# A change to a kernel

A Trainium2 kernel in Tile. Each change is traced through the code before it is run; then its result is given, and at the end why.

## The inputs

From the reference program:

~~~python
D_MODEL = 2048
BATCH = 1
SEQ = 256
DEPTH = 2
N_RET_HEADS = 8
RET_HEAD_DIM = 128
RET_WIDTH = N_RET_HEADS * RET_HEAD_DIM
N_MLA_HEADS = 8
MLA_NOPE_DIM = 128
MLA_ROPE_DIM = 64
MLA_QK_DIM = MLA_NOPE_DIM + MLA_ROPE_DIM
MLA_V_DIM = 128
MLA_Q_RANK = 512
MLA_KV_RANK = 512
MLA_WIDTH = N_MLA_HEADS * MLA_V_DIM
MIX_WIDTH_A = RET_WIDTH + MLA_WIDTH
SPLIT_A = (RET_WIDTH, 2 * RET_WIDTH, 3 * RET_WIDTH,
           3 * RET_WIDTH + MLA_Q_RANK,
           3 * RET_WIDTH + MLA_Q_RANK + MLA_KV_RANK,
           3 * RET_WIDTH + MLA_Q_RANK + MLA_KV_RANK + MLA_ROPE_DIM)
IN_WIDTH_A = SPLIT_A[-1] + MIX_WIDTH_A
CONV_WIDTH = D_MODEL
CONV_KERNEL = 31
IN_WIDTH_C = 3 * CONV_WIDTH
CHUNK = 128
Q_BLOCK = 128
ROPE_BASE = 10000.0
EPS = 1e-6
N_EVEN = (DEPTH + 1) // 2
N_ODD = DEPTH // 2
kernel_name = 'hybrid_retention_mla_conformer'
_drawn_inputs = setup_inputs
def setup_inputs(seed: int = 0) -> dict:
    key = jax.random.key(seed)
    ks = jax.random.split(key, 24)
    f32 = jnp.float32
    def nrm(k, shape, scale):
        return jax.random.normal(k, shape, f32) * scale
    def gain(k, shape):
        return 1.0 + 0.02 * jax.random.normal(k, shape, f32)
    x = jax.random.normal(ks[0], (BATCH, SEQ, D_MODEL), f32)
    offs = jax.random.randint(ks[1], (BATCH, 1), 0, 1024, dtype=jnp.int32)
    positions = offs + jnp.arange(SEQ, dtype=jnp.int32)[None, :]
    E, O = N_EVEN, N_ODD
    return {
        'x': x,
        'positions': positions,
        'a_norm_g': gain(ks[2], (E, D_MODEL)),
        'a_w_in': nrm(ks[3], (E, D_MODEL, IN_WIDTH_A), D_MODEL ** -0.5),
        'a_q_a_norm_g': gain(ks[4], (E, MLA_Q_RANK)),
        'a_w_q_b': nrm(ks[5], (E, MLA_Q_RANK, N_MLA_HEADS * MLA_QK_DIM), MLA_Q_RANK ** -0.5),
        'a_kv_a_norm_g': gain(ks[6], (E, MLA_KV_RANK)),
        'a_w_kv_b': nrm(ks[7], (E, MLA_KV_RANK, N_MLA_HEADS * (MLA_NOPE_DIM + MLA_V_DIM)), MLA_KV_RANK ** -0.5),
        'a_q_norm_g': gain(ks[8], (E, MLA_QK_DIM)),
        'a_k_norm_g': gain(ks[9], (E, MLA_QK_DIM)),
        'a_ret_norm_g': gain(ks[10], (E, RET_WIDTH)),
        'a_w_out': nrm(ks[11], (E, MIX_WIDTH_A, D_MODEL), MIX_WIDTH_A ** -0.5),
        'c_norm_g': gain(ks[12], (O, D_MODEL)),
        'c_w_in': nrm(ks[13], (O, D_MODEL, IN_WIDTH_C), D_MODEL ** -0.5),
        'c_conv_w': nrm(ks[14], (O, CONV_KERNEL, CONV_WIDTH), CONV_KERNEL ** -0.5),
        'c_conv_b': 0.02 * jax.random.normal(ks[15], (O, CONV_WIDTH), f32),
        'c_ln_g': gain(ks[16], (O, CONV_WIDTH)),
        'c_ln_b': 0.02 * jax.random.normal(ks[17], (O, CONV_WIDTH), f32),
        'c_w_out': nrm(ks[18], (O, CONV_WIDTH, D_MODEL), CONV_WIDTH ** -0.5),
    }
def setup_inputs(seed=0):
    import zlib
    import numpy as np
    out = dict(_drawn_inputs(seed))
    spreads = {}
    factors = {'a_norm_g': 3.225,
     'a_q_a_norm_g': 8.0,
     'a_kv_a_norm_g': 8.0,
     'a_q_norm_g': 8.0,
     'a_k_norm_g': 8.0,
     'a_ret_norm_g': 20.629,
     'c_norm_g': 6.096,
     'c_conv_b': 11.728,
     'c_ln_g': 26.868,
     'c_ln_b': 26.642}
    for name, (base, spread) in spreads.items():
        noise = np.random.default_rng([zlib.crc32(name.encode()), seed]).standard_normal(out[name].shape)
        drawn = base * np.exp(spread * noise) if base else spread * noise
        out[name] = __import__('jax').numpy.asarray(drawn.astype(out[name].dtype))
    for name, factor in factors.items():
        out[name] = (out[name] * factor).astype(out[name].dtype)
    return out
~~~

## The kernel

This version passes the check below. Parts that the changes do not touch are left out, as marked.

~~~python
from contextlib import ExitStack
import concourse.bass as bass
import concourse.bacc as bacc
import concourse.tile as tile
from concourse import mybir
F32 = mybir.dt.float32
F32R = mybir.dt.float32r
I32 = mybir.dt.int32
AF = mybir.ActivationFunctionType
ALU = mybir.AluOpType
AX = mybir.AxisListType
PSUM = bass.MemoryType.PSUM
P = 128
T = 256
D = 2048
KT = D // P
EPS = 1e-6
HEADS = 8
RKS = 4
NOPE = 128
ROPE = 64
QK = NOPE + ROPE
SCALE = QK ** -0.5
TAPS = 31
RVC = 272
TAP_RATE = 8
MAGIC = 12582912.0
TWO_PI = 6.283185307179586
C1 = 6.28125
C2 = 0.0019340515136718750
C3 = TWO_PI - C1 - C2
HALF_PI = 1.5707963267948966
PI_LO = 3.1415925
CA = dict(g=0, invp=16, sgn=17, inv=18)
CA_N = 18 + 32
CB = dict(qa=0, kva=4, ret=8, qn=16, kn=17, cg=18, cb=34, lg=50, lb=66, qr=82, kr=146, cw=210)
CB_1 = 210
CB_N = CB_1 + KT * TAPS
def body(ctx, tc, a):
    nc = tc.nc
    act = nc.scalar.activation
    V = nc.vector
    G = nc.gpsimd
    wpool = ctx.enter_context(tc.tile_pool(name="wpool", bufs=1))
    spool = ctx.enter_context(tc.tile_pool(name="spool", bufs=1))
    cpool = ctx.enter_context(tc.tile_pool(name="cpool", bufs=1))
    tpool = ctx.enter_context(tc.tile_pool(name="tpool", bufs=4))
    mpool = ctx.enter_context(tc.tile_pool(name="mpool", bufs=2))
    psm = ctx.enter_context(tc.tile_pool(name="psm", bufs=4, space=PSUM))
    psx = ctx.enter_context(tc.tile_pool(name="psx", bufs=4, space=PSUM))
    uid = [0]
    def nm(s):
        uid[0] += 1
        return f"{s}_{uid[0]}"
    def slot(i, dt=F32):
        return spool.tile([P, 2048], dt, tag=f"s{i}", name=nm(f"s{i}"))
    def tmp():
        return tpool.tile([P, 512], F32, tag="t", name=nm("t"))
    def small(n=16):
        return mpool.tile([P, n], F32, tag=f"m{n}", name=nm("m"), bufs=12)
    def mmps():
        return psm.tile([P, 512], F32, tag="mm", name=nm("mm"))
    def auxps():
        return psx.tile([P, 512], F32, tag="aux", name=nm("aux"))
    def ts(out, in0, s1, s2, op0, op1, eng=None):
        (eng or V).tensor_scalar(out=out, in0=in0, scalar1=s1, scalar2=s2, op0=op0, op1=op1)
    def tt(out, in0, in1, op, eng=None):
        (eng or V).tensor_tensor(out=out, in0=in0, in1=in1, op=op)
    def stt(out, in0, s, in1, op0, op1):
        V.scalar_tensor_tensor(out=out, in0=in0, scalar=s, in1=in1, op0=op0, op1=op1)
    def two(ap):
        return ap.rearrange("p (a t) -> p a t", a=2)
    def both(ap, n=2):
        return ap.unsqueeze(1).broadcast_to((ap.shape[0], n, ap.shape[1]))
    clock = [0]
    due = []
    def later(n, fn):
        due.append((clock[0] + n, len(due), fn))
    conv_on = [None]
    def tick():
        clock[0] += 1
        if conv_on[0]:
            conv_on[0]()
        while True:
            ready = [e for e in due if e[0] <= clock[0] and e[2] is not None]
            if not ready:
                return
            e = min(ready, key=lambda e: e[:2])
            due[e[1]] = (e[0], e[1], None)
            e[2]()
    def flush():
        while any(e[2] is not None for e in due):
            tick()
    class Stream:
        def __init__(self):
            self.units = []
            self.raw = {}
            self.hl = {}
            self.dma_n = 0
            self.prep_n = 0
        def add(self, ap, eng):
            self.units.append((ap, eng))
            return len(self.units) - 1
        def dma_to(self, u):
            while self.dma_n < min(u + 1, len(self.units)):
                i = self.dma_n
                ap = self.units[i][0]
                n = ap.shape[1]
                r = wpool.tile([P, n], F32, tag="raw", name=nm("raw"), bufs=3)
                nc.sync.dma_start(r[:, :], ap)
                self.raw[i] = r
                self.dma_n += 1
        def prep_to(self, j):
            while self.prep_n < min(j + 1, 2 * len(self.units)):
                i = self.prep_n
                u, h = divmod(i, 2)
                if h == 0:
                    self.dma_to(u + 2)
                ap, eng = self.units[u]
                n = ap.shape[1] // 2
                src = self.raw[u][:, h * n:(h + 1) * n]
                hi = wpool.tile([P, n], F32R, tag="whi", name=nm("whi"), bufs=5)
                lo = wpool.tile([P, n], F32R, tag="wlo", name=nm("wlo"), bufs=5)
                act(hi[:, :], src, AF.Copy)
                tt(lo[:, :], src, hi[:, :].bitcast(F32), ALU.subtract, eng)
                self.hl[i] = (hi, lo)
                self.prep_n += 1
        def half(self, u, h):
            j = 2 * u + h
            tick()
            self.prep_to(j + 4)
            return self.hl.pop(j)
    st = Stream()
    def mm3(ps, l, r, start, stop):
        (lh, ll), (rh, rl) = l, r
        mm = nc.tensor.matmul
        mm(ps, lh, rh, start=start, stop=False, skip_group_check=True)
        mm(ps, lh, rl, start=False, stop=False, skip_group_check=True)
        mm(ps, ll, rh, start=False, stop=stop, skip_group_check=True)
    def rs_chain(out, src, dim):
        n = out.shape[1]
        pn = out.shape[0]
        def t():
            return tmp()[:pn, :n] if n > 16 else small()[:pn, :n]
        v = t()
        ts(v, src, 1.0 / dim, EPS, ALU.mult, ALU.add)
        y = t()
        act(y, v, AF.Ln)
        act(y, y, AF.Exp, scale=-0.5)
        q = t()
        stt(q, y, -0.5, y, ALU.mult, ALU.mult)
        tt(q, q, v, ALU.mult)
        stt(out, q, 1.5, y, ALU.add, ALU.mult)
# ... lines 154 to 156 left out
    u_qk, u_b = {}, {}
    for h in range(HEADS):
        u_qk[h] = [st.add(a["w_in"][4 + 2 * h + i], V) for i in range(2)]
# ... lines 160 to 163 left out
    u_ab = [st.add(a["c_in"][i], G) for i in range(32)]
    u_cg = [st.add(a["c_in"][32 + i], G) for i in range(16)]
    u_co1 = [st.add(a["c_out1"][i], G) for i in range(8)]
    u_co2 = [st.add(a["c_out2"][i], G) for i in range(8)]
    ca = cpool.tile([P, CA_N], F32, name="ca")
    cb = cpool.tile([P, CB_N], F32, name="cb")
    ident = cpool.tile([P, P], F32, name="ident")
    amask = cpool.tile([P, T], F32, name="amask")
    ones = cpool.tile([P, P], F32, name="ones")
# ... lines 173 to 177 left out
    xl = [slot(4, F32R), slot(5, F32R)]
    def kk(tiles, k):
        return tiles[k // 8][:, (k % 8) * T:(k % 8 + 1) * T]
    for q in range(8):
# ... lines 182 to 187 left out
    def x_split(q):
        for k in range(2 * q, 2 * q + 2):
            g = ca[:, k:k + 1]
            act(kk(xh, k), kk(xr, k), AF.Copy, scale=g)
            stt(kk(xl, k), kk(xr, k), g, kk(xh, k).bitcast(F32), ALU.mult, ALU.subtract)
# ... lines 193 to 202 left out
    R = cpool.tile([P, T], F32, tag="R", name="R")
    e0 = cpool.tile([P, 1280], F32, tag="e", name="e0")
    Rt = cpool.tile([P, 2], F32, name="Rt")
    def token_cols(dst, acc, dim):
        ps = auxps()
        for t in range(2):
            nc.tensor.matmul(ps[:, t:t + 1], acc[:, t * P:(t + 1) * P], ones[:, 0:1], start=True, stop=True)
        rs_chain(dst, ps[:, 0:2], dim)
    def bcast_rs(dst, acc, dim):
        n = dst.shape[1]
        ps = auxps()
        nc.tensor.matmul(ps[:, :n], ones[:, :], acc, start=True, stop=True)
        rs_chain(dst, ps[:, :n], dim)
    def kgroup(units, ncols, nk, rhs, hook=None):
        banks = [mmps() for _ in range(ncols // 2)]
        total = len(units) * nk
        k = 0
        for u in units:
            for h in range(2):
                hi, lo = st.half(u, h)
                for i in range(nk // 2):
                    if hook:
                        hook(k)
                    for c in range(ncols):
                        o = (i * ncols + c) * P
                        mm3(banks[c // 2][:, (c % 2) * T:(c % 2 + 1) * T],
                            (hi[:, o:o + P], lo[:, o:o + P]), rhs(k),
                            k == 0 and c % 2 == 0, k == total - 1)
                    k += 1
        return banks
    def col(ps, u, rhs):
        for h in range(2):
            hi, lo = st.half(u, h)
            for i in range(8):
                k = h * 8 + i
                mm3(ps, (hi[:, i * P:(i + 1) * P], lo[:, i * P:(i + 1) * P]), rhs(k), k == 0, k == KT - 1)
    def pair(us, rhs):
        ps = mmps()
        for c in range(2):
            col(ps[:, c * T:(c + 1) * T], us[c], rhs)
        return ps
    def xrhs(k):
        return kk(xh, k), kk(xl, k)
    ch = slot(7, F32R)
    cl = slot(8, F32R)
    rc = cpool.tile([P, 4], F32, name="rc")
    cosR, sinR = e0[:, 0:T], e0[:, T:2 * T]
    rt = e0[:, 512:1024].rearrange("p (w t s d) -> p w t s d", w=2, t=2, s=2)
    krope = e0[:, 1024:1152].rearrange("p (t d) -> p t d", t=2)
    kbase = e0[:, 1152:1280].rearrange("p (t d) -> p t d", t=2)
    x_split(0)
    st.prep_to(1)
    x_split(1)
    def first_hook(k):
        if k % 2 == 0 and k // 2 + 2 < 8:
            x_split(k // 2 + 2)
    cq = kgroup(u_cq, 4, 2, xrhs, first_hook)
    craw = []
    def latent(banks, which):
        base = 1024 * which
        c = craw[0]
        for b in range(2):
            tt(two(c[:, base + 512 * b:base + 512 * b + 512]), two(banks[b][:, :]), both(R[:, :]), ALU.mult)
        s = tmp()
        s2 = tmp()
        act(s[:, :], c[:, base:base + 512], AF.Square)
        act(s2[:, :], c[:, base + 512:base + 1024], AF.Square)
        tt(s[:, :], s[:, :], s2[:, :], ALU.add)
        tt(s[:, 0:T], s[:, 0:T], s[:, T:512], ALU.add)
        later(3, lambda: token_cols(rc[:, 2 * which:2 * which + 2], s, 512))
# ... lines 273 to 277 left out
    def angles():
# ... lines 279 to 281 left out
        V.tensor_scalar(out=ang[:, 0:T], in0=posf[:, 0:T], scalar1=ca[:, CA["invp"]:CA["invp"] + 1], scalar2=None, op0=ALU.mult)
# ... lines 283 to 285 left out
        NA = T + 64
# ... lines 287 to 290 left out
        V.tensor_scalar(out=n_[:, NA:2 * NA], in0=n_[:, NA:2 * NA], scalar1=MAGIC, scalar2=None, op0=ALU.add)
        V.tensor_scalar(out=n_, in0=n_, scalar1=MAGIC, scalar2=None, op0=ALU.subtract)
# ... lines 293 to 296 left out
        V.tensor_scalar(out=red[:, NA:2 * NA], in0=red[:, NA:2 * NA], scalar1=HALF_PI, scalar2=None, op0=ALU.add)
# ... lines 298 to 301 left out
    def rope_tables(sin, cos):
        tt(cosR, cos[:, 0:T], R[:, :], ALU.mult)
        stt(sinR, sin[:, 0:T], ca[:, CA["sgn"]:CA["sgn"] + 1], R[:, :], ALU.mult, ALU.mult)
        for w in range(2):
            g = cb[:, CB["qr"] + 64 * w:CB["qr"] + 64 * w + 64]
            for t in range(2):
                c32, s32 = cos[:, T + 32 * t:T + 32 * t + 32], sin[:, T + 32 * t:T + 32 * t + 32]
                tt(two(rt[:, w, t, 0, :]), two(g), both(c32), ALU.mult)
                stt(rt[:, w, t, 1, 0:32], g[:, 32:64], -1.0, s32, ALU.mult, ALU.mult)
                tt(rt[:, w, t, 1, 32:64], g[:, 0:32], s32, ALU.mult)
    sincos = angles()
    def norm_x():
        bcast_rs(R[:, :], sq[:, 0:T], D)
        token_cols(Rt[:, :], sq, D)
        craw.append(slot(6))
        latent(cq, 0)
        rope_tables(*sincos)
# ... lines 319 to 325 left out
    for c in range(4):
        pst = [mmps(), mmps()]
        for uh in range(2):
            for h in range(2):
                hi, lo = st.half(u_rv[c][uh], h)
                for i in range(4):
# ... lines 332 to 334 left out
                    for t in range(2):
                        tk = slice(t * P, (t + 1) * P)
                        mm3(pst[t][:, :RVC], (rh[:, tk], rl[:, tk]), (hi[:, w], lo[:, w]), k == 0, k == KT - 1)
        for t in range(2):
            n = RVC if c < 3 else 208
            act(vret[:, t * 1024 + c * RVC:t * 1024 + c * RVC + n], pst[t][:, 0:n], AF.Copy, scale=Rt[:, t:t + 1])
            if c == 3:
                act(krope[:, t, :], pst[t][:, 208:272], AF.Copy, scale=Rt[:, t:t + 1])
    ksq = cpool.tile([P, 2], F32, name="ksq")
    for t in range(2):
        m = tmp()
        act(m[:, 128:192], krope[:, t, :], AF.Square, accum_out=ksq[:, t:t + 1])
        tt(m[:, 0:64], krope[:, t, :], rt[:, 1, t, 0, :], ALU.mult)
        tt(m[:, 64:96], krope[:, t, 32:64], rt[:, 1, t, 1, 0:32], ALU.mult)
        tt(m[:, 96:128], krope[:, t, 0:32], rt[:, 1, t, 1, 32:64], ALU.mult)
        tt(kbase[:, t, :], m[:, 0:64], m[:, 64:128], ALU.add)
    retn = slot(13)
    def ret_rope(ps):
        m1 = tmp()
        m2 = tmp()
        tt(two(m1[:, :]), two(ps[:, :]), both(cosR), ALU.mult)
        tt(two(m2[64:128, :]), two(ps[0:64, :]), both(sinR[0:64, :]), ALU.mult)
        tt(two(m2[0:64, :]), two(ps[64:128, :]), both(sinR[64:128, :]), ALU.mult)
        tt(m1[:, :], m1[:, :], m2[:, :], ALU.add)
        return m1
    def ret_scores(h, m1):
        sps = auxps()
        nc.tensor.matmul(sps[:, 0:T], m1[:, T:T + P], m1[:, 0:T], start=True, stop=True)
        nc.tensor.matmul(sps[:, T:T + P], m1[:, T + P:2 * T], m1[:, P:T], start=True, stop=True)
        s = tmp()
        tt(s[:, 0:T], sps[:, 0:T], dmask[:, h * T:(h + 1) * T], ALU.mult)
        tt(s[:, T:T + P], sps[:, T:T + P], dmask[:, h * T:h * T + P], ALU.mult)
        later(2, lambda: ret_out(h, s))
    rbank = [None]
    def ret_out(h, s):
        if h % 2 == 0:
            rbank[0] = auxps()
        rps = rbank[0]
        o = (h % 2) * T
        nc.tensor.matmul(rps[:, o:o + T], vret[:, h * P:(h + 1) * P], s[:, 0:T], start=True, stop=False)
        nc.tensor.matmul(rps[:, o + P:o + T], vret[:, 1024 + h * P:1024 + (h + 1) * P], s[:, T:T + P], start=False, stop=True)
        if h % 2 == 1:
            sqr = tmp()
            act(sqr[:, :], rps[:, :], AF.Square)
            later(1, lambda: ret_norm(h - 1, rps, sqr))
    def ret_norm(h0, rps, sqr):
        rr = tmp()
        bcast_rs(rr[:, :], sqr[:, :], P)
        for i in range(2):
            h = h0 + i
            stt(retn[:, h * T:(h + 1) * T], rps[:, i * T:(i + 1) * T], cb[:, CB["ret"] + h:CB["ret"] + h + 1],
                rr[:, i * T:(i + 1) * T], ALU.mult, ALU.mult)
    vm = slot(11)
    qkr = slot(12)
    qT = slot(14)
    kT = slot(1)
    rT = slot(6)
    def bproj(u, base):
        pst = [mmps(), mmps()]
        for h in range(2):
            hi, lo = st.half(u, h)
            for i in range(2):
                k = 2 * h + i
                w = slice(i * 512, (i + 1) * 512)
                for t in range(2):
                    sl = slice(base + k * T + t * P, base + k * T + (t + 1) * P)
                    mm3(pst[t][:, :], (ch[:, sl], cl[:, sl]), (hi[:, w], lo[:, w]), k == 0, k == 3)
        return pst
    def evac_tok(dst, off, pst, which):
        for t in range(2):
            o = t * 1024 + off if which != 2 else t * 512
            r = rc[:, 2 * (which == 1) + t:2 * (which == 1) + t + 1]
            act(dst[:, o:o + 512], pst[t][:, :], AF.Copy, scale=r)
    def head_norm(which, t, nope):
        n0 = nope[:, t * 1024:(t + 1) * 1024]
        ssum = small()
# ... lines 411 to 422 left out
        rs_chain(r[:, 0:8], ssum[:, 0:8], QK)
        def per_head(ap, n):
            return ap.unsqueeze(2).broadcast_to((P, 8, n))
        n3 = n0.rearrange("p (h d) -> p h d", h=8)
# ... lines 427 to 439 left out
        else:
            tt(o3, both(kbase[:, t, :], 8), per_head(r[:, 0:8], ROPE), ALU.mult)
    def transpose_nope(which, dst, nope, hp):
        ps = auxps()
        for i in range(2):
            for t in range(2):
                o = t * 1024 + (2 * hp + i) * P
                nc.tensor.transpose(ps[:, i * T + t * P:i * T + (t + 1) * P], nope[:, o:o + P], ident[:, :])
        act(dst[:, hp * 512:(hp + 1) * 512], ps[:, :], AF.Copy, scale=cb[:, CB["qn"] + which:CB["qn"] + which + 1])
    def transpose_rope(which, pp):
        ps = auxps()
        for i in range(2):
            for t in range(2):
                o = 1024 * which + t * 512 + (2 * pp + i) * P
                nc.tensor.transpose(ps[:, i * T + t * P:i * T + (t + 1) * P], qkr[:, o:o + P], ident[:, :])
        act(rT[:, 1024 * which + pp * 512:1024 * which + (pp + 1) * 512], ps[:, :], AF.Copy)
    def heads_to_features(which, dst, nope, lag):
        for t in range(2):
            head_norm(which, t, nope)
        for hp in range(4):
            later(lag + hp // 2, lambda hp=hp: transpose_nope(which, dst, nope, hp))
        for pp in range(2):
            later(lag + 2, lambda pp=pp: transpose_rope(which, pp))
    nope = slot(0)
    for h in range(HEADS):
        m1 = ret_rope(pair(u_qk[h], xrhs))
        later(2, lambda h=h, m1=m1: ret_scores(h, m1))
        if h < 3:
            pst = bproj(u_b[h], 0)
            if h < 2:
                evac_tok(nope, h * 512, pst, 0)
            else:
                evac_tok(qkr, 0, pst, 2)
                heads_to_features(0, qT, nope, 5)
        elif h < 7:
            pst = bproj(u_b[h], 1024)
            if h < 5:
                evac_tok(vm, (h - 3) * 512, pst, 1)
            else:
                if h == 5:
                    nope = slot(0)
                evac_tok(nope, (h - 5) * 512, pst, 1)
                if h == 6:
                    heads_to_features(1, kT, nope, 4)
    att = slot(7)
    asl = []
    def att_scores(h):
        sps = auxps()
        rb = (h % 2) * 64
        ro = (h // 2) * T
        qn = qT[:, h * T:(h + 1) * T]
        kn = kT[:, h * T:(h + 1) * T]
        qr = rT[rb:rb + 64, ro:ro + T]
        kr = rT[rb:rb + 64, 1024 + ro:1024 + ro + T]
        mm = nc.tensor.matmul
        mm(sps[:, 0:P], qn[:, 0:P], kn[:, 0:P], start=True, stop=False)
        mm(sps[:, 0:P], qr[:, 0:P], kr[:, 0:P], start=False, stop=True)
        mm(sps[:, P:384], qn[:, P:T], kn, start=True, stop=False)
        mm(sps[:, P:384], qr[:, P:T], kr, start=False, stop=True)
        s = asl[0][:, (h % 3) * 384:(h % 3 + 1) * 384]
        mx = small()
        cols = [(0, P), (P, 384)]
        for t in range(2):
            c0, c1 = cols[t]
            V.tensor_tensor_reduce(out=s[:, c0:c1], in0=sps[:, c0:c1], in1=amask[:, T - (c1 - c0):T], scale=1.0, scalar=-3.0e38,
                                   op0=ALU.add, op1=ALU.max, accum_out=mx[:, t:t + 1])
        V.tensor_scalar(out=mx[:, 2:4], in0=mx[:, 0:2], scalar1=-SCALE, scalar2=None, op0=ALU.mult)
        for t in range(2):
            c0, c1 = cols[t]
            act(s[:, c0:c1], s[:, c0:c1], AF.Exp, bias=mx[:, 2 + t:3 + t], scale=SCALE, accum_out=mx[:, 4 + t:5 + t])
        V.reciprocal(mx[:, 6:8], mx[:, 4:6])
        for t in range(2):
            c0, c1 = cols[t]
            V.tensor_scalar(out=s[:, c0:c1], in0=s[:, c0:c1], scalar1=mx[:, 6 + t:7 + t], scalar2=None, op0=ALU.mult)
        later(3, lambda: att_transpose(h, s))
    def att_transpose(h, s):
        pt = auxps()
        for i in range(3):
            nc.tensor.transpose(pt[:, i * P:(i + 1) * P], s[:, i * P:(i + 1) * P], ident[:, :])
        pT = asl[0][:, 1152 + (h % 2) * 384:1152 + (h % 2 + 1) * 384]
        act(pT, pt[:, 0:384], AF.Copy)
        later(1, lambda: att_out(h, pT))
    def att_out(h, pT):
        ops = auxps()
        nc.tensor.matmul(ops[:, 0:T], vm[:, h * P:(h + 1) * P], pT[:, 0:T], start=True, stop=False)
        nc.tensor.matmul(ops[:, P:T], vm[:, 1024 + h * P:1024 + (h + 1) * P], pT[:, T:384], start=False, stop=True)
        act(att[:, h * T:(h + 1) * T], ops[:, 0:T], AF.Copy)
    def att_start():
        asl.append(slot(10))
        for h in range(HEADS):
            later(2 * h, lambda h=h: att_scores(h))
        later(2 * HEADS + 3, att_end)
    gt = [slot(0), slot(8)]
    mh, ml, x1 = [], [], []
    ready = [0, False]
    def att_end():
        mh.extend([slot(9, F32R), slot(10, F32R)])
        ml.extend([slot(12, F32R), slot(1, F32R)])
        x1.extend([slot(14), slot(11)])
        for i in range(2):
            G.dma_start(x1[i][:, :], a["x"][:, i * 2048:(i + 1) * 2048])
        nc.scalar.preload_act_table_set("silu_and_others")
        ready[1] = True
        mix_to(ready[0])
    mixed = [0]
    def mix_to(n):
        while mixed[0] < n:
            j = mixed[0]
            mixed[0] += 1
            src = retn if j < 4 else att
            o = (j % 4) * 512
            m = tmp()
            g = gt[j // 4][:, o:o + 512]
            act(g, g, AF.Silu)
            tt(m[:, :], src[:, o:o + 512], g, ALU.mult)
            act(mh[j // 4][:, o:o + 512], m[:, :], AF.Copy)
            tt(ml[j // 4][:, o:o + 512], m[:, :], mh[j // 4][:, o:o + 512].bitcast(F32), ALU.subtract)
    later(5, att_start)
    for j in range(8):
        ps = pair(u_gate[2 * j:2 * j + 2], xrhs)
        o = (j % 4) * 512
        tt(two(gt[j // 4][:, o:o + 512]), two(ps[:, :]), both(R[:, :]), ALU.mult)
        ready[0] = j + 1
        if ready[1]:
            mix_to(j + 1)
    flush()
    mix_to(8)
    def mrhs(k):
        return kk(mh, k), kk(ml, k)
    yh = [slot(2, F32R), slot(3, F32R)]
    yl = [slot(4, F32R), slot(5, F32R)]
    nh = [slot(6, F32R), slot(7, F32R)]
    nl = []
    e1 = cpool.tile([P, 1280], F32, tag="e", name="e1")
    acc = e1[:, 0:512]
    R1 = cpool.tile([P, T], F32, tag="R", name="R1")
    def cg(k):
        return cb[:, CB["cg"] + k:CB["cg"] + k + 1]
    for j in range(8):
        ps = pair(u_out[2 * j:2 * j + 2], mrhs)
        o = (j % 4) * 512
        xs = x1[j // 4][:, o:o + 512]
        tt(xs, ps[:, :], xs, ALU.add)
        for i in range(2):
            k = 2 * j + i
            act(kk(yh, k), kk(x1, k), AF.Copy, scale=cg(k))
            stt(kk(yl, k), kk(x1, k), cg(k), kk(yh, k).bitcast(F32), ALU.mult, ALU.subtract)
        if j == 0:
            act(acc, xs, AF.Square)
        else:
            m = tmp()
            act(m[:, :], xs, AF.Square)
            tt(acc, acc, m[:, :], ALU.add)
    tt(acc[:, 0:T], acc[:, 0:T], acc[:, T:512], ALU.add)
    def norm_x1():
        bcast_rs(R1[:, :], acc[:, 0:T], D)
        nl.extend([slot(12, F32R), slot(1, F32R)])
        for j in range(8):
            o = (j % 4) * 512
            m = tmp()
            tt(two(m[:, :]), two(x1[j // 4][:, o:o + 512]), both(R1[:, :]), ALU.mult)
            for i in range(2):
                k = 2 * j + i
                mk = m[:, i * T:(i + 1) * T]
                act(kk(nh, k), mk, AF.Copy, scale=cg(k))
                stt(kk(nl, k), mk, cg(k), kk(nh, k).bitcast(F32), ALU.mult, ALU.subtract)
    def yrhs(k):
        return kk(yh, k), kk(yl, k)
    def nrhs(k):
        return kk(nh, k), kk(nl, k)
    UP = TAPS - 1 + T
    upt = [slot(13), slot(9), slot(10)]
    def upad(c, lo, n):
        o = (c % 7) * UP + lo
        return upt[c // 7][:, o:o + n]
    for c in range(16):
        G.memset(upad(c, 0, TAPS - 1), 0.0)
    dd = [slot(0), slot(8)]
    ops_q = []
    def conv_ops(c, ps, o):
        d = ps[:, o:o + T]
        w = CB["cw"] + c * TAPS
        def init():
            act(d, upad(c, TAPS - 1, T), AF.Identity, bias=cb[:, CB["cb"] + c:CB["cb"] + c + 1],
                scale=cb[:, w + TAPS - 1:w + TAPS])
        def tap(i):
            return lambda: stt(d, upad(c, i, T), cb[:, w + i:w + i + 1], d, ALU.mult, ALU.add)
        return [init] + [tap(i) for i in range(TAPS - 1)]
    K = e1[:, 1024:1280]
    s1 = e1[:, 0:512]
    s2 = e1[:, 512:1024]
    def ds(q):
        return dd[q // 4][:, (q % 4) * 512:(q % 4) * 512 + 512]
    def centre(q, src):
        tt(two(ds(q)), two(src), both(K), ALU.subtract)
        if q == 0:
            V.tensor_copy(s1, ds(q))
            act(s2, ds(q), AF.Square)
        else:
            m = tmp()
            act(m[:, :], ds(q), AF.Square)
            tt(s1, s1, ds(q), ALU.add)
            tt(s2, s2, m[:, :], ALU.add)
    def shift():
        m = tmp()
        tt(m[:, :], ds(0), ds(1), ALU.add)
        tt(m[:, 0:T], m[:, 0:T], m[:, T:512], ALU.add)
        def f():
            kps = auxps()
            nc.tensor.matmul(kps[:, 0:T], ones[:, :], m[:, 0:T], start=True, stop=True)
            V.tensor_scalar(out=K, in0=kps[:, 0:T], scalar1=1.0 / 512, scalar2=None, op0=ALU.mult)
            centre(0, ds(0))
            centre(1, ds(1))
        later(2, f)
    def conv_fin(p, ps):
        def f():
            if p < 2:
                act(ds(p), ps[:, :], AF.Copy)
                if p == 1:
                    shift()
            else:
                centre(p, ps[:, :])
        return f
    def drain(n):
        for _ in range(min(n, len(ops_q))):
            ops_q.pop(0)()
    later(1, norm_x1)
    conv_on[0] = lambda: drain(TAP_RATE)
    for c in range(16):
        ps = pair(u_ab[2 * c:2 * c + 2], yrhs if c < 1 else nrhs)
        sg = tmp()
        if c < 1:
            tt(two(sg[:, :]), two(ps[:, :]), both(R1[:, :]), ALU.mult)
            act(sg[:, T:512], sg[:, T:512], AF.Sigmoid)
            tt(upad(c, TAPS - 1, T), sg[:, 0:T], sg[:, T:512], ALU.mult)
        else:
            act(sg[:, 0:T], ps[:, T:512], AF.Sigmoid)
            tt(upad(c, TAPS - 1, T), ps[:, 0:T], sg[:, 0:T], ALU.mult)
        if c % 2 == 1:
            cps = auxps()
            for z in zip(conv_ops(c - 1, cps, 0), conv_ops(c, cps, T)):
                ops_q.extend(z)
            ops_q.append(conv_fin(c // 2, cps))
    cgt = [slot(2), slot(3)]
    for j in range(8):
        ps = pair(u_cg[2 * j:2 * j + 2], nrhs)
        o = (j % 4) * 512
        act(cgt[j // 4][:, o:o + 512], ps[:, :], AF.Silu)
    conv_on[0] = None
    drain(len(ops_q))
    flush()
    tt(s1[:, 0:T], s1[:, 0:T], s1[:, T:512], ALU.add)
    tt(s2[:, 0:T], s2[:, 0:T], s2[:, T:512], ALU.add)
    lps = auxps()
    nc.tensor.matmul(lps[:, 0:T], ones[:, :], s1[:, 0:T], start=True, stop=True)
    nc.tensor.matmul(lps[:, T:512], ones[:, :], s2[:, 0:T], start=True, stop=True)
    mu = tmp()
    V.tensor_scalar(out=mu[:, 0:T], in0=lps[:, 0:T], scalar1=1.0 / D, scalar2=None, op0=ALU.mult)
    m = tmp()
    tt(m[:, 0:T], mu[:, 0:T], mu[:, 0:T], ALU.mult)
    stt(m[:, 0:T], m[:, 0:T], -float(D), lps[:, T:512], ALU.mult, ALU.add)
    ls = cpool.tile([P, T], F32, tag="R", name="ls")
    rs_chain(ls[:, :], m[:, 0:T], D)
    zh = [slot(4, F32R), slot(5, F32R)]
    zl = [slot(9, F32R), slot(10, F32R)]
    for j in range(8):
        o = (j % 4) * 512
        d = ds(j)
        tt(two(d), two(d), both(mu[:, 0:T]), ALU.subtract)
        tt(two(d), two(d), both(ls[:, :]), ALU.mult)
        for i in range(2):
            k = 2 * j + i
            act(kk(dd, k), kk(dd, k), AF.Silu, bias=cb[:, CB["lb"] + k:CB["lb"] + k + 1],
                scale=cb[:, CB["lg"] + k:CB["lg"] + k + 1])
        tt(d, d, cgt[j // 4][:, o:o + 512], ALU.mult)
        act(zh[j // 4][:, o:o + 512], d, AF.Copy)
        tt(zl[j // 4][:, o:o + 512], d, zh[j // 4][:, o:o + 512].bitcast(F32), ALU.subtract)
    def zrhs(k):
        return kk(zh, k), kk(zl, k)
    def store(j, ps, n):
        for i in range(n):
            w = 512 // n
            o = (j % 4) * 512 + i * w
            xs = x1[j // 4][:, o:o + w]
            tt(xs, ps[:, i * w:(i + 1) * w], xs, ALU.add)
            nc.sync.dma_start(a["out"][:, j * 512 + i * w:j * 512 + (i + 1) * w], xs)
    banks = kgroup(u_co1, 8, 2, zrhs)
    for j in range(4):
        store(j, banks[j], 1)
    for j in range(4):
        ps = mmps()
        for c in range(2):
            col(ps[:, c * T:(c + 1) * T], u_co2[2 * j + c], zrhs)
            o = j * 512 + c * T
            xs = x1[1][:, o:o + T]
            tt(xs, ps[:, c * T:(c + 1) * T], xs, ALU.add)
            nc.sync.dma_start(a["out"][:, 2048 + o:2048 + o + T], xs)
def layout(i):
    import numpy as np
    f = np.float32
    A = lambda n: np.asarray(i[n])
    o = {}
    def feat(v):
        return v.reshape(-1, P).T
    def colt(w):
        k, n = w.shape
        return np.ascontiguousarray(w.reshape(k // P, P, n // P, P).transpose(2, 1, 0, 3)).reshape(n // P, P, -1)
    def kmaj(w, nk):
        k, n = w.shape
        return np.ascontiguousarray(w.reshape(k // P // nk, nk, P, n).transpose(0, 2, 1, 3)).reshape(k // P // nk, P, nk * n)
    def chunks(w, c):
        k, n = w.shape
        return np.ascontiguousarray(w.reshape(k // P, P, n // c, c).transpose(2, 1, 0, 3))
# ... lines 753 to 776 left out
    def inv(d):
        e = -np.arange(0, d, 2, dtype=f) / f(d)
        return np.power(10000.0, e.astype(np.float64)).astype(f)
    def rows(v):
        return np.broadcast_to(v[None, :], (P, v.shape[0]))
# ... lines 782 to 784 left out
    qn, kn = A("a_q_norm_g")[0], A("a_k_norm_g")[0]
# ... lines 786 to 792 left out
    lg = np.log1p(-(2.0 ** (-5.0 - np.arange(HEADS))))
# ... lines 794 to 797 left out
def kernel(**inputs):
# ... lines 799 to 804 left out
    for name, v in arrays.items():
        t = nc.dram_tensor(f"in_{name}", v.shape, mybir.dt.from_np(v.dtype), kind="ExternalInput").ap()
        feeds[f"in_{name}"] = v
        aps[name] = t
    aps["out"] = nc.dram_tensor("out0", (P, KT * T), F32, kind="ExternalOutput").ap()
    with tile.TileContext(nc) as tc:
        with ExitStack() as ctx:
            ctx.enter_context(tc.manual_schedule(engines={mybir.EngineType.PE}))
            body(ctx, tc, aps)
    r = run_bass_kernel_spmd(nc, [feeds], core_ids=[0])
    y = np.asarray(r.results[0]["out0"]).reshape(P, KT, T)
    return np.ascontiguousarray(y.transpose(2, 1, 0)).reshape(1, T, D)
~~~

## The check

Each version is built for the chip and then run in the instruction-level simulator with its race detector on. The run must end, and the outputs must be finite and agree with the reference within bounds. A version can fail by a data race, a semaphore race, a deadlock, NaN or inf, wrong values, a read of memory that it has not written, or a refusal by the build. The simulator fills memory that was never written with NaN and refuses most reads of bytes that still belong to an earlier tile. Tile gives a tile its slot at its first write; tiles of one tag take their slots in the order in which the code first writes them, while other ready work may be reordered; a deadlock over slots is found when the kernel is built. The race detector takes semaphore waits and drains, with what follows from them, as order. Queue order serves between TensorE's matmuls and transposes, except in the row-tile case below; on another engine it does not order a compute instruction's write after an earlier compute instruction's read, whatever the distance. It also counts as data races, when nothing orders them, two engines on one PSUM bank and 32-partition quadrant, reads included; two matmuls from different row tiles of one tiling mode into one bank and quadrant; and two Pool instructions in which different Q7 cores both read or both write the same 16 partitions, the cores being counted from each operand's start partition. A wait on an engine's compute instruction covers its earlier compute instructions. Most reads of SBUF or PSUM bytes last written under another tensor's name are refused, padding included.

## Change 1, to the kernel above

~~~diff
--- before.py
+++ after.py
@@ -23,7 +23,8 @@
 SCALE = QK ** -0.5
 TAPS = 31
 RVC = 272
-TAP_RATE = 8
+TAP_RATE = 6.4
+ENG = {mybir.EngineType.PE, mybir.EngineType.Activation, mybir.EngineType.DVE}
 MAGIC = 12582912.0
 TWO_PI = 6.283185307179586
 C1 = 6.28125
@@ -44,7 +45,7 @@
     wpool = ctx.enter_context(tc.tile_pool(name="wpool", bufs=1))
     spool = ctx.enter_context(tc.tile_pool(name="spool", bufs=1))
     cpool = ctx.enter_context(tc.tile_pool(name="cpool", bufs=1))
-    tpool = ctx.enter_context(tc.tile_pool(name="tpool", bufs=4))
+    tpool = ctx.enter_context(tc.tile_pool(name="tpool", bufs=6))
     mpool = ctx.enter_context(tc.tile_pool(name="mpool", bufs=2))
     psm = ctx.enter_context(tc.tile_pool(name="psm", bufs=4, space=PSUM))
     psx = ctx.enter_context(tc.tile_pool(name="psx", bufs=4, space=PSUM))
@@ -95,9 +96,9 @@
         def __init__(self):
             self.units = []
             self.raw = {}
-            self.hl = {}
-            self.dma_n = 0
-            self.prep_n = 0
+            self.hi = {}
+            self.lo = {}
+            self.dma_n = self.hi_n = self.lo_n = 0
         def add(self, ap, eng):
             self.units.append((ap, eng))
             return len(self.units) - 1
@@ -110,26 +111,33 @@
                 nc.sync.dma_start(r[:, :], ap)
                 self.raw[i] = r
                 self.dma_n += 1
-        def prep_to(self, j):
-            while self.prep_n < min(j + 1, 2 * len(self.units)):
-                i = self.prep_n
-                u, h = divmod(i, 2)
+        def part(self, i):
+            u, h = divmod(i, 2)
+            n = self.units[u][0].shape[1] // 2
+            return u, h, n
+        def hi_to(self, j):
+            while self.hi_n < min(j + 1, 2 * len(self.units)):
+                u, h, n = self.part(self.hi_n)
                 if h == 0:
                     self.dma_to(u + 2)
-                ap, eng = self.units[u]
-                n = ap.shape[1] // 2
-                src = self.raw[u][:, h * n:(h + 1) * n]
                 hi = wpool.tile([P, n], F32R, tag="whi", name=nm("whi"), bufs=5)
-                lo = wpool.tile([P, n], F32R, tag="wlo", name=nm("wlo"), bufs=5)
-                act(hi[:, :], src, AF.Copy)
-                tt(lo[:, :], src, hi[:, :].bitcast(F32), ALU.subtract, eng)
-                self.hl[i] = (hi, lo)
-                self.prep_n += 1
+                act(hi[:, :], self.raw[u][:, h * n:(h + 1) * n], AF.Copy)
+                self.hi[self.hi_n] = hi
+                self.hi_n += 1
+        def lo_to(self, j):
+            while self.lo_n < min(j + 1, 2 * len(self.units)):
+                u, h, n = self.part(self.lo_n)
+                lo = wpool.tile([P, n], F32R, tag="wlo", name=nm("wlo"), bufs=4)
+                tt(lo[:, :], self.raw[u][:, h * n:(h + 1) * n], self.hi[self.lo_n][:, :].bitcast(F32),
+                   ALU.subtract, self.units[u][1])
+                self.lo[self.lo_n] = lo
+                self.lo_n += 1
         def half(self, u, h):
             j = 2 * u + h
             tick()
-            self.prep_to(j + 4)
-            return self.hl.pop(j)
+            self.lo_to(j + 3)
+            self.hi_to(j + 4)
+            return self.hi[j], self.lo[j]
     st = Stream()
     def mm3(ps, l, r, start, stop):
         (lh, ll), (rh, rl) = l, r
@@ -251,8 +259,11 @@
     krope = e0[:, 1024:1152].rearrange("p (t d) -> p t d", t=2)
     kbase = e0[:, 1152:1280].rearrange("p (t d) -> p t d", t=2)
     x_split(0)
-    st.prep_to(1)
+    st.hi_to(1)
+    st.lo_to(1)
     x_split(1)
+    st.hi_to(3)
+    st.lo_to(2)
     def first_hook(k):
         if k % 2 == 0 and k // 2 + 2 < 8:
             x_split(k // 2 + 2)
@@ -349,19 +360,20 @@
         tt(m[:, 96:128], krope[:, t, 0:32], rt[:, 1, t, 1, 32:64], ALU.mult)
         tt(kbase[:, t, :], m[:, 0:64], m[:, 64:128], ALU.add)
     retn = slot(13)
-    def ret_rope(ps):
-        m1 = tmp()
+    ring = slot(1)
+    def ret_rope(h, ps):
+        m1 = ring[:, (h % 2) * 512:(h % 2) * 512 + 512]
         m2 = tmp()
-        tt(two(m1[:, :]), two(ps[:, :]), both(cosR), ALU.mult)
+        tt(two(m1), two(ps[:, :]), both(cosR), ALU.mult)
         tt(two(m2[64:128, :]), two(ps[0:64, :]), both(sinR[0:64, :]), ALU.mult)
         tt(two(m2[0:64, :]), two(ps[64:128, :]), both(sinR[64:128, :]), ALU.mult)
-        tt(m1[:, :], m1[:, :], m2[:, :], ALU.add)
+        tt(m1, m1, m2[:, :], ALU.add)
         return m1
     def ret_scores(h, m1):
         sps = auxps()
         nc.tensor.matmul(sps[:, 0:T], m1[:, T:T + P], m1[:, 0:T], start=True, stop=True)
         nc.tensor.matmul(sps[:, T:T + P], m1[:, T + P:2 * T], m1[:, P:T], start=True, stop=True)
-        s = tmp()
+        s = ring[:, 1024 + (h % 2) * 512:1024 + (h % 2) * 512 + 384]
         tt(s[:, 0:T], sps[:, 0:T], dmask[:, h * T:(h + 1) * T], ALU.mult)
         tt(s[:, T:T + P], sps[:, T:T + P], dmask[:, h * T:h * T + P], ALU.mult)
         later(2, lambda: ret_out(h, s))
@@ -387,7 +399,7 @@
     vm = slot(11)
     qkr = slot(12)
     qT = slot(14)
-    kT = slot(1)
+    kT = []
     rT = slot(6)
     def bproj(u, base):
         pst = [mmps(), mmps()]
@@ -462,8 +474,8 @@
             later(lag + 2, lambda pp=pp: transpose_rope(which, pp))
     nope = slot(0)
     for h in range(HEADS):
-        m1 = ret_rope(pair(u_qk[h], xrhs))
-        later(2, lambda h=h, m1=m1: ret_scores(h, m1))
+        m1 = ret_rope(h, pair(u_qk[h], xrhs))
+        later(4, lambda h=h, m1=m1: ret_scores(h, m1))
         if h < 3:
             pst = bproj(u_b[h], 0)
             if h < 2:
@@ -480,15 +492,16 @@
                     nope = slot(0)
                 evac_tok(nope, (h - 5) * 512, pst, 1)
                 if h == 6:
-                    heads_to_features(1, kT, nope, 4)
-    att = slot(7)
+                    kT.append(slot(7))
+                    heads_to_features(1, kT[0], nope, 5)
+    att = []
     asl = []
     def att_scores(h):
         sps = auxps()
         rb = (h % 2) * 64
         ro = (h // 2) * T
         qn = qT[:, h * T:(h + 1) * T]
-        kn = kT[:, h * T:(h + 1) * T]
+        kn = kT[0][:, h * T:(h + 1) * T]
         qr = rT[rb:rb + 64, ro:ro + T]
         kr = rT[rb:rb + 64, 1024 + ro:1024 + ro + T]
         mm = nc.tensor.matmul
@@ -507,11 +520,13 @@
         for t in range(2):
             c0, c1 = cols[t]
             act(s[:, c0:c1], s[:, c0:c1], AF.Exp, bias=mx[:, 2 + t:3 + t], scale=SCALE, accum_out=mx[:, 4 + t:5 + t])
+        later(1, lambda: att_scale(h, s, mx, cols))
+    def att_scale(h, s, mx, cols):
         V.reciprocal(mx[:, 6:8], mx[:, 4:6])
         for t in range(2):
             c0, c1 = cols[t]
             V.tensor_scalar(out=s[:, c0:c1], in0=s[:, c0:c1], scalar1=mx[:, 6 + t:7 + t], scalar2=None, op0=ALU.mult)
-        later(3, lambda: att_transpose(h, s))
+        later(2, lambda: att_transpose(h, s))
     def att_transpose(h, s):
         pt = auxps()
         for i in range(3):
@@ -523,7 +538,9 @@
         ops = auxps()
         nc.tensor.matmul(ops[:, 0:T], vm[:, h * P:(h + 1) * P], pT[:, 0:T], start=True, stop=False)
         nc.tensor.matmul(ops[:, P:T], vm[:, 1024 + h * P:1024 + (h + 1) * P], pT[:, T:384], start=False, stop=True)
-        act(att[:, h * T:(h + 1) * T], ops[:, 0:T], AF.Copy)
+        if h == 0:
+            att.append(slot(1))
+        act(att[0][:, h * T:(h + 1) * T], ops[:, 0:T], AF.Copy)
     def att_start():
         asl.append(slot(10))
         for h in range(HEADS):
@@ -534,7 +551,7 @@
     ready = [0, False]
     def att_end():
         mh.extend([slot(9, F32R), slot(10, F32R)])
-        ml.extend([slot(12, F32R), slot(1, F32R)])
+        ml.extend([slot(12, F32R), slot(7, F32R)])
         x1.extend([slot(14), slot(11)])
         for i in range(2):
             G.dma_start(x1[i][:, :], a["x"][:, i * 2048:(i + 1) * 2048])
@@ -546,7 +563,7 @@
         while mixed[0] < n:
             j = mixed[0]
             mixed[0] += 1
-            src = retn if j < 4 else att
+            src = retn if j < 4 else att[0]
             o = (j % 4) * 512
             m = tmp()
             g = gt[j // 4][:, o:o + 512]
@@ -554,7 +571,7 @@
             tt(m[:, :], src[:, o:o + 512], g, ALU.mult)
             act(mh[j // 4][:, o:o + 512], m[:, :], AF.Copy)
             tt(ml[j // 4][:, o:o + 512], m[:, :], mh[j // 4][:, o:o + 512].bitcast(F32), ALU.subtract)
-    later(5, att_start)
+    later(7, att_start)
     for j in range(8):
         ps = pair(u_gate[2 * j:2 * j + 2], xrhs)
         o = (j % 4) * 512
@@ -568,7 +585,7 @@
         return kk(mh, k), kk(ml, k)
     yh = [slot(2, F32R), slot(3, F32R)]
     yl = [slot(4, F32R), slot(5, F32R)]
-    nh = [slot(6, F32R), slot(7, F32R)]
+    nh = [slot(6, F32R), slot(1, F32R)]
     nl = []
     e1 = cpool.tile([P, 1280], F32, tag="e", name="e1")
     acc = e1[:, 0:512]
@@ -593,7 +610,7 @@
     tt(acc[:, 0:T], acc[:, 0:T], acc[:, T:512], ALU.add)
     def norm_x1():
         bcast_rs(R1[:, :], acc[:, 0:T], D)
-        nl.extend([slot(12, F32R), slot(1, F32R)])
+        nl.extend([slot(12, F32R), slot(7, F32R)])
         for j in range(8):
             o = (j % 4) * 512
             m = tmp()
@@ -651,58 +668,33 @@
             centre(0, ds(0))
             centre(1, ds(1))
         later(2, f)
-    def conv_fin(p, ps):
-        def f():
-            if p < 2:
-                act(ds(p), ps[:, :], AF.Copy)
-                if p == 1:
-                    shift()
-            else:
-                centre(p, ps[:, :])
-        return f
-    def drain(n):
-        for _ in range(min(n, len(ops_q))):
-            ops_q.pop(0)()
-    later(1, norm_x1)
-    conv_on[0] = lambda: drain(TAP_RATE)
-    for c in range(16):
-        ps = pair(u_ab[2 * c:2 * c + 2], yrhs if c < 1 else nrhs)
-        sg = tmp()
-        if c < 1:
-            tt(two(sg[:, :]), two(ps[:, :]), both(R1[:, :]), ALU.mult)
-            act(sg[:, T:512], sg[:, T:512], AF.Sigmoid)
-            tt(upad(c, TAPS - 1, T), sg[:, 0:T], sg[:, T:512], ALU.mult)
-        else:
-            act(sg[:, 0:T], ps[:, T:512], AF.Sigmoid)
-            tt(upad(c, TAPS - 1, T), ps[:, 0:T], sg[:, 0:T], ALU.mult)
-        if c % 2 == 1:
-            cps = auxps()
-            for z in zip(conv_ops(c - 1, cps, 0), conv_ops(c, cps, T)):
-                ops_q.extend(z)
-            ops_q.append(conv_fin(c // 2, cps))
-    cgt = [slot(2), slot(3)]
-    for j in range(8):
-        ps = pair(u_cg[2 * j:2 * j + 2], nrhs)
-        o = (j % 4) * 512
-        act(cgt[j // 4][:, o:o + 512], ps[:, :], AF.Silu)
-    conv_on[0] = None
-    drain(len(ops_q))
-    flush()
-    tt(s1[:, 0:T], s1[:, 0:T], s1[:, T:512], ALU.add)
-    tt(s2[:, 0:T], s2[:, 0:T], s2[:, T:512], ALU.add)
-    lps = auxps()
-    nc.tensor.matmul(lps[:, 0:T], ones[:, :], s1[:, 0:T], start=True, stop=True)
-    nc.tensor.matmul(lps[:, T:512], ones[:, :], s2[:, 0:T], start=True, stop=True)
-    mu = tmp()
-    V.tensor_scalar(out=mu[:, 0:T], in0=lps[:, 0:T], scalar1=1.0 / D, scalar2=None, op0=ALU.mult)
-    m = tmp()
-    tt(m[:, 0:T], mu[:, 0:T], mu[:, 0:T], ALU.mult)
-    stt(m[:, 0:T], m[:, 0:T], -float(D), lps[:, T:512], ALU.mult, ALU.add)
-    ls = cpool.tile([P, T], F32, tag="R", name="ls")
-    rs_chain(ls[:, :], m[:, 0:T], D)
-    zh = [slot(4, F32R), slot(5, F32R)]
-    zl = [slot(9, F32R), slot(10, F32R)]
-    for j in range(8):
+    zh, zl = [], []
+    def norm_sums():
+        tt(s1[:, 0:T], s1[:, 0:T], s1[:, T:512], ALU.add)
+        tt(s2[:, 0:T], s2[:, 0:T], s2[:, T:512], ALU.add)
+        later(2, norm_conv)
+    def norm_conv():
+        lps = auxps()
+        nc.tensor.matmul(lps[:, 0:T], ones[:, :], s1[:, 0:T], start=True, stop=True)
+        nc.tensor.matmul(lps[:, T:512], ones[:, :], s2[:, 0:T], start=True, stop=True)
+        mu = tmp()
+        V.tensor_scalar(out=mu[:, 0:T], in0=lps[:, 0:T], scalar1=1.0 / D, scalar2=None, op0=ALU.mult)
+        m = tmp()
+        tt(m[:, 0:T], mu[:, 0:T], mu[:, 0:T], ALU.mult)
+        stt(m[:, 0:T], m[:, 0:T], -float(D), lps[:, T:512], ALU.mult, ALU.add)
+        ls = cpool.tile([P, T], F32, tag="R", name="ls")
+        rs_chain(ls[:, :], m[:, 0:T], D)
+        zh.extend([slot(4, F32R), slot(5, F32R)])
+        zl.extend([slot(9, F32R), slot(10, F32R)])
+        for j in range(8):
+            z_todo.append(lambda j=j: z_pair(j, mu, ls))
+        z_run()
+    gates = [0]
+    z_todo = []
+    def z_run():
+        while z_todo and 8 - len(z_todo) < gates[0]:
+            z_todo.pop(0)()
+    def z_pair(j, mu, ls):
         o = (j % 4) * 512
         d = ds(j)
         tt(two(d), two(d), both(mu[:, 0:T]), ALU.subtract)
@@ -714,6 +706,63 @@
         tt(d, d, cgt[j // 4][:, o:o + 512], ALU.mult)
         act(zh[j // 4][:, o:o + 512], d, AF.Copy)
         tt(zl[j // 4][:, o:o + 512], d, zh[j // 4][:, o:o + 512].bitcast(F32), ALU.subtract)
+    def conv_fin(p, ps):
+        def f():
+            if p < 2:
+                act(ds(p), ps[:, :], AF.Copy)
+                if p == 1:
+                    shift()
+            else:
+                centre(p, ps[:, :])
+                if p == 7:
+                    later(0, norm_sums)
+        return f
+    def drain(n):
+        for _ in range(min(n, len(ops_q))):
+            ops_q.pop(0)()
+    def glu_late(c, ps):
+        sg = tmp()
+        tt(two(sg[:, :]), two(ps[:, :]), both(R1[:, :]), ALU.mult)
+        act(sg[:, T:512], sg[:, T:512], AF.Sigmoid)
+        tt(upad(c, TAPS - 1, T), sg[:, 0:T], sg[:, T:512], ALU.mult)
+        conv_add(c)
+    def glu(c, ps):
+        sg = tmp()
+        act(sg[:, 0:T], ps[:, T:512], AF.Sigmoid)
+        def f():
+            tt(upad(c, TAPS - 1, T), ps[:, 0:T], sg[:, 0:T], ALU.mult)
+            conv_add(c)
+        later(1, f)
+    def conv_add(c):
+        if c % 2 == 1:
+            cps = auxps()
+            for z in zip(conv_ops(c - 1, cps, 0), conv_ops(c, cps, T)):
+                ops_q.extend(z)
+            ops_q.append(conv_fin(c // 2, cps))
+    later(2, norm_x1)
+    owed = [0.0]
+    def pace():
+        owed[0] = owed[0] + TAP_RATE if ops_q else 0.0
+        n = int(owed[0])
+        owed[0] -= n
+        drain(n)
+    conv_on[0] = pace
+    for c in range(16):
+        ps = pair(u_ab[2 * c:2 * c + 2], yrhs if c < 2 else nrhs)
+        if c < 2:
+            later(2, lambda c=c, ps=ps: glu_late(c, ps))
+        else:
+            glu(c, ps)
+    cgt = [slot(2), slot(3)]
+    for j in range(8):
+        ps = pair(u_cg[2 * j:2 * j + 2], nrhs)
+        o = (j % 4) * 512
+        act(cgt[j // 4][:, o:o + 512], ps[:, :], AF.Silu)
+        gates[0] = j + 1
+        z_run()
+    conv_on[0] = None
+    drain(len(ops_q))
+    flush()
     def zrhs(k):
         return kk(zh, k), kk(zl, k)
     def store(j, ps, n):
@@ -726,14 +775,12 @@
     banks = kgroup(u_co1, 8, 2, zrhs)
     for j in range(4):
         store(j, banks[j], 1)
-    for j in range(4):
+    for c in range(8):
         ps = mmps()
-        for c in range(2):
-            col(ps[:, c * T:(c + 1) * T], u_co2[2 * j + c], zrhs)
-            o = j * 512 + c * T
-            xs = x1[1][:, o:o + T]
-            tt(xs, ps[:, c * T:(c + 1) * T], xs, ALU.add)
-            nc.sync.dma_start(a["out"][:, 2048 + o:2048 + o + T], xs)
+        col(ps[:, 0:T], u_co2[c], zrhs)
+        xs = x1[1][:, c * T:(c + 1) * T]
+        tt(xs, ps[:, 0:T], xs, ALU.add)
+        nc.sync.dma_start(a["out"][:, 2048 + c * T:2048 + (c + 1) * T], xs)
 def layout(i):
     import numpy as np
     f = np.float32
@@ -809,7 +856,7 @@
     aps["out"] = nc.dram_tensor("out0", (P, KT * T), F32, kind="ExternalOutput").ap()
     with tile.TileContext(nc) as tc:
         with ExitStack() as ctx:
-            ctx.enter_context(tc.manual_schedule(engines={mybir.EngineType.PE}))
+            ctx.enter_context(tc.manual_schedule(engines=ENG))
             body(ctx, tc, aps)
     r = run_bass_kernel_spmd(nc, [feeds], core_ids=[0])
     y = np.asarray(r.results[0]["out0"]).reshape(P, KT, T)
~~~

### Trace

1. The hunks in order.
 - Constants: `TAP_RATE` becomes 6.4; `ENG` adds Activation and DVE to the manual schedule.
 - `tpool` goes from 4 to 6 bufs.
 - `Stream` is split into `hi_to` and `lo_to`; tag `wlo` goes from 5 to 4 bufs; the start-up calls change.
 - `ret_rope` and `ret_scores` put m1 and s in `ring`, tag s1; the lag goes from 2 to 4.
 - kT moves to s7 and att to s1, both created late; ml[1] and nl[1] move to s7, nh[1] to s1; heads lag becomes 5.
 - `att_scale` is split off; `att_start` moves to 7 ticks.
 - Conv: the GLU is deferred, c<2 uses `yrhs`, pacing is fractional, and the final norm and `z_pair` become queued functions.
 - Output: one PSUM bank per column of `u_co2`.

2. Does the new prefetch order starve a slot? With three engines in code order, each first write is safe if it finds a slot whose accesses all come earlier in the code. At start, with raw 0,1,2 loaded, `hi_to(1)` makes hi 0,1; `lo_to(1)` makes lo 0,1. `hi_to(3)` loads raw 3 over raw 0, whose two lo reads are already issued; `lo_to(2)` follows. `half(0,0)`: `lo_to(3)` fills the fourth lo, then `hi_to(4)` makes the fifth hi and loads raw 4 over raw 1, whose reads are lo 2 and 3, just issued.
 General trip j: lo j+3 takes lo j-1's slot and hi j+4 takes hi j-1's; both were last read by matmuls issued before `half(j)`. If j+4 is 2u, raw u+2 replaces raw u-1, last read by lo 2u-1 = j+3, issued one line above. `self.hi[j+3]` exists from the previous trip. At the end both loops stop at `2 * len(self.units)`. No cycle here.

3. Space: tpool grows by 2·512·4 = 4096 bytes. The largest `wlo` tile is half an rv unit, 4·272·4 = 4352 bytes, and one is dropped. Net -256 bytes; every slot tag already existed.

4. Ring hazards. Count ticks from the head loop: a head takes 6 (four in `pair`, two in `bproj`), head 7 takes four. `ret_scores(h)` runs at 6h+8, `ret_out` at 6h+10; for h=7: pair ends 46, scores 50, out 52, norm 53. m1 for h+2 is written at 6h+16, after the reads at 6h+8. s halves start at 1024 and 1536, 384 wide, ending at 1920 < 2048. Reads stay inside the 384 columns written. The earlier holder of s1 stands in lines left out; nothing printed reads it after head 0.

5. Does `ret_out`'s bank, live from 22 to 29 for heads 2 and 3, starve aux? Six transposes fall at 23 to 25. Each bank among those is drained by one ACT copy straight after, so three other slots of four serve them; slots come from those released. For heads 6 and 7 the span is 46 to 53, with transposes at 47 to 49: the same shape.

6. kT in s7: ch is last read by `bproj` at h=6, tick 42; the first kT write is at 47. rT and kT are complete at 49; `att_scores(0)` runs at 53. `att_start` is due at 46+7 = 53, after `ret_out(7)` at 52, so s10 and s9 contents used by retention are finished whichever of the two they are. att's slot s1 is created in `att_out(0)`, at 53+4 = 57, after ring's last read at 52. gt[0] in s0 is written from 50, after the nope transposes at 47 and 48.

7. Attention lags: scores at 2h, scale 2h+1, transpose 2h+3, out 2h+4. For h=7: 14, 15, 17, 18; `att_end` at 19 then reuses s14, s11, s12, s7, s9 and s10 with their last reads issued. s in the `h % 3` ring is rewritten at +6, after the transpose at +3. mx lives one extra tick among 12 smalls. `att[0]` exists before `mix_to` reaches j=4, since `ready[1]` is set only in `att_end`.

8. Conv start. Is nh read before it is written? `norm_x1` runs at tick 2 of this stage; c=2, the first `nrhs` user, starts at tick 9. R1 is written at tick 2; `glu_late(0)` runs at 6 and `glu_late(1)` at 10. nl takes s12 and s7, the ml tiles, finished with the `u_out` matmuls. nh takes s6 and s1; att was last read by `mix_to(8)`. Deferring the multiply by R1 to both halves for c=1 is the same algebra. The mm banks hold at most the current pair and the deferred one.

9. Conv middle. `conv_add` queues 63 ops per pair, about 10 ticks at 6.4. The first group enters at 10 and eight groups end near 89, inside 96 ticks. Each upad is written before `conv_add` queues its taps, and upad indices 0 to 15 map to separate places in three tiles. `shift`'s f runs 2 ticks after group 1, while group 2's `centre` comes about 10 ticks after, so K is set first. cps takes its bank at `init`, so few are live.

10. Tail. `norm_sums` follows `conv_fin(7)`; two ticks on, `norm_conv` uses s4 and s5 (yl, last read at c=1) and s9, s10 (upads, last tap done). ls takes R1's slot after `glu_late(1)`. mu stays live through `z_pair(7)`, but after it only m and three `rs_chain` tmps are drawn: five of six. `z_run` releases j only while `8 - len(z_todo) < gates[0]`, so cgt j is written first; `flush()` finishes before `zrhs` is read.

11. Does any ACT read collide with DVE on a bank? In `glu`, DVE reads `ps[:, 0:T]` together with sg, which ACT made from the same bank, so ACT's read is ordered before it. The conv inits and taps share d within one bank tensor; the Trainium skill says any two engines collide per bank and quadrant, and Tile's bank tracking orders such pairs within a tensor. In the output loop each column has its own bank, 256 columns written and 256 read.

12. Weighing: angles, head_norm, latent and kernel are partly left out and are not judged. Nothing printed fails. The riskiest access is raw u+2's DMA over raw u-1, closed by `self.lo_to(j + 3)` standing before `self.hi_to(j + 4)`; next is ring in s1 from head 0. The forecast is a pass, with slot deadlock under the three-engine manual order as the main residual risk.

Verdict before the run: it passes the check (chance of passing: 83 in 100).

### Result

The version passed the check.

## Why change 1 passed

A near version read memory that it had not written, or went out of bounds:

~~~text
RuntimeError: Attempt to read data for sbuf tensor s3_861_7415 (id: 747) accessed memory that's potentially conflicting with
  - s3_536_4027 (line 57, 
~~~

From that version to this one:

~~~diff
--- before.py
+++ after.py
@@ -688,18 +688,23 @@
         zl.extend([slot(9, F32R), slot(10, F32R)])
         for j in range(8):
-            later(j // 2, lambda j=j: z_pair(j, mu, ls))
+            z_todo.append(lambda j=j: z_pair(j, mu, ls))
+        z_run()
+    gates = [0]
+    z_todo = []
+    def z_run():
+        while z_todo and 8 - len(z_todo) < gates[0]:
+            z_todo.pop(0)()
     def z_pair(j, mu, ls):
-        if True:
-            o = (j % 4) * 512
-            d = ds(j)
-            tt(two(d), two(d), both(mu[:, 0:T]), ALU.subtract)
-            tt(two(d), two(d), both(ls[:, :]), ALU.mult)
-            for i in range(2):
-                k = 2 * j + i
-                act(kk(dd, k), kk(dd, k), AF.Silu, bias=cb[:, CB["lb"] + k:CB["lb"] + k + 1],
-                    scale=cb[:, CB["lg"] + k:CB["lg"] + k + 1])
-            tt(d, d, cgt[j // 4][:, o:o + 512], ALU.mult)
-            act(zh[j // 4][:, o:o + 512], d, AF.Copy)
-            tt(zl[j // 4][:, o:o + 512], d, zh[j // 4][:, o:o + 512].bitcast(F32), ALU.subtract)
+        o = (j % 4) * 512
+        d = ds(j)
+        tt(two(d), two(d), both(mu[:, 0:T]), ALU.subtract)
+        tt(two(d), two(d), both(ls[:, :]), ALU.mult)
+        for i in range(2):
+            k = 2 * j + i
+            act(kk(dd, k), kk(dd, k), AF.Silu, bias=cb[:, CB["lb"] + k:CB["lb"] + k + 1],
+                scale=cb[:, CB["lg"] + k:CB["lg"] + k + 1])
+        tt(d, d, cgt[j // 4][:, o:o + 512], ALU.mult)
+        act(zh[j // 4][:, o:o + 512], d, AF.Copy)
+        tt(zl[j // 4][:, o:o + 512], d, zh[j // 4][:, o:o + 512].bitcast(F32), ALU.subtract)
     def conv_fin(p, ps):
         def f():
@@ -754,4 +759,6 @@
         o = (j % 4) * 512
         act(cgt[j // 4][:, o:o + 512], ps[:, :], AF.Silu)
+        gates[0] = j + 1
+        z_run()
     conv_on[0] = None
     drain(len(ops_q))
~~~

The easiest place to break was the gate read in the new tail: `tt(d, d, cgt[j // 4][:, o:o + 512], ALU.mult)`. `norm_conv` is now queued, so it can run before every gate has been written.

Counting ticks from the start of the conv loop, 8 × 63 = 504 ops at 6.4 a tick, starting at tick 11, end at tick 89. `norm_sums` runs in that tick and `norm_conv` at 91. Gate j is evacuated after tick 64 + 4(j + 1): j=5 after 88, j=6 after 92, j=7 after 96.

The near version's `later(j // 2, ...)` puts pairs 6 and 7 at tick 94. By that count pair 7 reads the last 512 columns of `cgt[1]` (s3) before they are written. They still belong to the earlier s3 tile, likely `yh[1]`. That fits the message, which gives s3_861 against s3_536; the exact read is likely, since the message does not print it.

In the passing version `8 - len(z_todo) < gates[0]` releases pairs 0 to 5 at 91. Pairs 6 and 7 run only after `gates[0] = j + 1` for their own gate. The deciding rule, from the check, refuses most reads of bytes last written under another tensor's name, and this one is a plain VectorE operand. On a chip such a read would likely take stale data (not run).

The trace in hindsight. The forecast was right. Step 10 decided it: it quotes the release condition and concludes that gate j is written first, which is the line the near version lacks. Step 9's 63 ops and end near 89 recount correctly.

Step 12 ranked the raw-tile DMA and the ring as riskiest and left the gate read out. The result settles the slot-deadlock doubt under `ENG` and the aux-bank doubt of step 5. Step 4's earlier holder of s1 and step 6's retention contents of s9 and s10 rested on left-out lines; this run passed with them.

To carry over. When a tail that read finished tiles is moved into callbacks beside the loop that writes them, count the ticks of each reader against the last write it needs, and look for a release condition tied to that write rather than a fixed delay.
